# A change to a kernel

A Trainium2 kernel in Tile. Each change is traced through the code before it is run; then its result is given, and at the end why.

## The inputs

From the reference program:

~~~python
D_MODEL = 1024
BATCH = 1
SEQ = 1024
DEPTH = 2
HEAD_DIM = 64
SB_HEADS = 4
MLA_HEADS = 4
RWKV_HEADS = 8
SB_WIDTH = SB_HEADS * HEAD_DIM
MLA_WIDTH = MLA_HEADS * HEAD_DIM
RWKV_WIDTH = RWKV_HEADS * HEAD_DIM
MIX_WIDTH = SB_WIDTH + MLA_WIDTH + RWKV_WIDTH
MLA_Q_LORA = 192
MLA_KV_LORA = 128
MLA_NOPE_DIM = 64
MLA_ROPE_DIM = 32
MLA_V_DIM = HEAD_DIM
ROPE_THETA = 10000.0
RWKV_DECAY_LORA = 64
RWKV_AAA_LORA = 64
RWKV_GATE_LORA = 128
RWKV_GN_EPS = 64e-5
SB_COLS = 3 * SB_WIDTH
MLA_COLS = MLA_Q_LORA + MLA_KV_LORA + MLA_ROPE_DIM
RWKV_COLS = 3 * RWKV_WIDTH + RWKV_DECAY_LORA + RWKV_AAA_LORA + RWKV_GATE_LORA
IN_COLS = SB_COLS + MLA_COLS + RWKV_COLS
D_FF = 2816
CONV_WIDTH = 3
Q_BLOCK = 128
LN_EPS = 1e-5
RMS_EPS = 1e-6
DEEPNORM_ALPHA = (2 * DEPTH) ** 0.25
DEEPNORM_BETA = (8 * DEPTH) ** -0.25
kernel_name = "hymba_style_sb_mla_rwkv7_deepnorm_convffn"
_drawn_inputs = setup_inputs
def setup_inputs(seed: int = 0) -> dict:
    key = jax.random.key(seed)
    ks = iter(jax.random.split(key, 32))
    L = DEPTH
    def nrm(shape, scale):
        return jax.random.normal(next(ks), shape, jnp.float32) * scale
    def unif(shape, lo, hi):
        return jax.random.uniform(next(ks), shape, jnp.float32, lo, hi)
    return {
        "x": nrm((BATCH, SEQ, D_MODEL), 1.0),
        "w_in": nrm((L, D_MODEL, IN_COLS), D_MODEL ** -0.5),
        "mla_q_norm": 1.0 + nrm((L, MLA_Q_LORA), 0.02),
        "mla_w_uq": nrm((L, MLA_Q_LORA, MLA_HEADS * (MLA_NOPE_DIM + MLA_ROPE_DIM)), MLA_Q_LORA ** -0.5),
        "mla_kv_norm": 1.0 + nrm((L, MLA_KV_LORA), 0.02),
        "mla_w_ukv": nrm((L, MLA_KV_LORA, MLA_HEADS * (MLA_NOPE_DIM + MLA_V_DIM)), MLA_KV_LORA ** -0.5),
        "rwkv_mu": unif((L, RWKV_COLS), 0.0, 1.0),
        "rwkv_w0": unif((L, RWKV_WIDTH), -6.5, -1.5),
        "rwkv_w2": nrm((L, RWKV_DECAY_LORA, RWKV_WIDTH), 0.1),
        "rwkv_a0": nrm((L, RWKV_WIDTH), 0.1),
        "rwkv_a2": nrm((L, RWKV_AAA_LORA, RWKV_WIDTH), RWKV_AAA_LORA ** -0.5),
        "rwkv_g2": nrm((L, RWKV_GATE_LORA, RWKV_WIDTH), RWKV_GATE_LORA ** -0.5),
        "rwkv_k_k": 0.85 + nrm((L, RWKV_WIDTH), 0.05),
        "rwkv_k_a": 1.0 + nrm((L, RWKV_WIDTH), 0.05),
        "rwkv_r_k": nrm((L, RWKV_HEADS, HEAD_DIM), 0.1),
        "rwkv_gn_g": 1.0 + nrm((L, RWKV_WIDTH), 0.02),
        "rwkv_gn_b": nrm((L, RWKV_WIDTH), 0.02),
        "w_o": nrm((L, MIX_WIDTH, D_MODEL), MIX_WIDTH ** -0.5 * DEEPNORM_BETA),
        "ln1_g": 1.0 + nrm((L, D_MODEL), 0.02),
        "ln1_b": nrm((L, D_MODEL), 0.02),
        "ffn_w_up": nrm((L, D_MODEL, 2 * D_FF), D_MODEL ** -0.5),
        "ffn_conv_w": nrm((L, CONV_WIDTH, D_FF), CONV_WIDTH ** -0.5),
        "ffn_conv_b": nrm((L, D_FF), 0.02),
        "ffn_w_down": nrm((L, D_FF, D_MODEL), D_FF ** -0.5 * DEEPNORM_BETA),
        "ln2_g": 1.0 + nrm((L, D_MODEL), 0.02),
        "ln2_b": nrm((L, D_MODEL), 0.02),
    }
def setup_inputs(seed=0):
    import zlib
    import numpy as np
    out = dict(_drawn_inputs(seed))
    spreads = {}
    factors = {'mla_q_norm': 8.0,
     'mla_kv_norm': 8.0,
     'rwkv_w2': 8.0,
     'rwkv_a0': 7.674,
     'rwkv_k_k': 5.383,
     'rwkv_k_a': 5.048,
     'rwkv_gn_g': 8.0,
     'rwkv_gn_b': 8.0,
     'ffn_conv_b': 8.0}
    for name, (base, spread) in spreads.items():
        noise = np.random.default_rng([zlib.crc32(name.encode()), seed]).standard_normal(out[name].shape)
        drawn = base * np.exp(spread * noise) if base else spread * noise
        out[name] = __import__('jax').numpy.asarray(drawn.astype(out[name].dtype))
    for name, factor in factors.items():
        out[name] = (out[name] * factor).astype(out[name].dtype)
    return out
~~~

## The kernel

This version passes the check below. Parts that the changes do not touch are left out, as marked.

~~~python
import math
from contextlib import ExitStack
import numpy as np
import concourse.bass as bass
import concourse.tile as tile
from concourse import mybir
from concourse.masks import make_identity, make_causal_mask
F32 = mybir.dt.float32
F32R = mybir.dt.float32r
AF = mybir.ActivationFunctionType
ALU = mybir.AluOpType
AX = mybir.AxisListType
PSUM = bass.MemoryType.PSUM
DRAM = bass.MemoryType.DRAM
P = 128
S = 1024
D = 1024
L = 2
KT = D // P
NT = S // P
IN_COLS = 2912
SBQ, SBK, SBV = 0, 256, 512
CQ, CKV, KROPE = 768, 960, 1088
RW = 1120
RWKV_COLS = 1792
DFF = 2816
NF = DFF // P
C = 64
NCH = S // C
HC = NCH // 2
W2 = HC * C
ALPHA = (2 * L) ** 0.25
LN_EPS = 1e-5
RMS_EPS = 1e-6
GN_EPS = 64e-5
EC = math.exp(-0.5)
SPLIT_MLA = (0, 0)
SPLIT_STICK = (0, 4)
MLA_AHEAD = 4
STREAM_ORDER = (-3, 0, 0, 1)
Y_LAG = 2
PRIORITY = {
    "wload": 100,
    "x_transpose": 20,
    "ln_apply": -30,
    "mla_prep": -10,
    "av_store": 10,
    "rw_prep": 20,
    "rw_chain_q": 80,
    "w_transpose": -10,
    "rw_chain_y2": -60,
    "rw_chain_s": 40,
    "mix_load": -10,
}
def prioritized(f):
    off = PRIORITY[f.__name__]
    def g(self, *a, **kw):
        with self.tc.high_priority(offset=off):
            return f(self, *a, **kw)
    return g
class Body:
    def __init__(self, ctx, tc, a):
        self.ctx, self.tc, self.nc, self.a = ctx, tc, tc.nc, a
        self.n = 0
        self.ptags = {}
        self.rot = 0
        self.sq = 0
        self.sn = self.kn = 0
    def nm(self, s):
        self.n += 1
        return f"{s}_{self.n}"
    def pool(self, ctx, name, bufs=1, **kw):
        return ctx.enter_context(self.tc.tile_pool(name=self.nm(name), bufs=bufs, **kw))
    def t(self, pool, shape, tag, dt=F32, bufs=None):
        kw = {} if bufs is None else {"bufs": bufs}
        return pool.tile(shape, dt, tag=tag, name=self.nm(tag), **kw)
    def psum(self, ctx, **tags):
        ps = self.pool(ctx, "psum", space=PSUM)
        for t, (w, b) in tags.items():
            self.ptags[t] = (ps, w, b)
    def pst(self, tag):
        ps, w, b = self.ptags[tag]
        return self.t(ps, [P, w], "ps" + tag, bufs=b)
    def mm_ps(self):
        return self.pst("mm")
    def ps1(self):
        return self.pst("ps")
    def ps2(self):
        self.rot = (self.rot + 1) % 4
        return self.pst(("pa", "py", "pa", "pq")[self.rot])
    def constants(self):
        nc, ctx = self.nc, self.ctx
        self.cp = cp = self.pool(ctx, "const")
        self.dr = self.pool(ctx, "dram", space=DRAM)
        self.ident = self.t(cp, [P, P], "ident")
        make_identity(nc, self.ident)
        self.identr = self.t(cp, [P, P], "identr", F32R)
        nc.vector.tensor_copy(self.identr, self.ident)
        self.negm = self.t(cp, [P, P], "negm", F32R)
        with ExitStack() as c:
# ... lines 101 to 105 left out
        with ExitStack() as c:
# ... lines 107 to 110 left out
            nc.vector.tensor_copy(self.bonesr, b)
            nc.vector.scalar_tensor_tensor(self.cent, b, -1.0 / 64, self.ident, op0=ALU.mult, op1=ALU.add)
        self.ones = self.t(cp, [P, 1], "ones")
        nc.vector.memset(self.ones, 1.0)
# ... lines 115 to 126 left out
        pv = self.permr.rearrange("p (b h i) -> p b h i", h=2, i=16)
        iv = self.ident.rearrange("p (b h i) -> p b h i", h=2, i=16)
        nc.vector.tensor_copy(pv[:, :, 0, :], iv[:, :, 1, :])
        nc.vector.tensor_copy(pv[:, :, 1, :], iv[:, :, 0, :])
# ... lines 131 to 134 left out
    def params(self, l):
        nc, a, cp = self.nc, self.a, self.cp
        with ExitStack() as c:
# ... lines 138 to 142 left out
            for name, n in rows:
                src = a[name][l]
                if name == "rwkv_r_k":
                    src = src.rearrange("(r h) k -> r (h k)", h=2)
                else:
                    src = src.rearrange("(r p) -> r p", p=P)
                nc.sync.dma_start(r0[o : o + n, :], src)
# ... lines 150 to 159 left out
            pv = self.t(cp, [P, 2, P], f"pv{l}")
            for j, r in enumerate((r0, r1)):
                pt = self.ps1()
                nc.tensor.transpose(pt[:, :P], r, self.ident)
                nc.scalar.copy(pv[:, j, :], pt[:, :P])
            om = self.t(cp, [P, 30], f"om{l}")
            nc.vector.tensor_scalar(om[:, 0:14], pv[:, 0, 0:14], -1.0, 1.0, op0=ALU.mult, op1=ALU.add)
            ka, w0, a0 = off["rwkv_k_a"], off["rwkv_w0"], off["rwkv_a0"]
            nc.vector.tensor_scalar(om[:, 14:18], pv[:, 0, ka : ka + 4], -0.5, 1.0, op0=ALU.mult, op1=ALU.add)
            for d, o_ in ((18, ka), (22, w0), (26, a0)):
                nc.vector.tensor_scalar(om[:, d : d + 4], pv[:, 0, o_ : o_ + 4], 0.5, None, op0=ALU.mult)
        self.pv, self.off, self.om = pv, off, om
    def pp(self, name, i=0):
        c = self.off[name] + i
        return self.pv[:, 0, c : c + 1]
    def split(self, hi, lo, src, eng=None):
        self.nc.scalar.copy(hi, src)
        (eng or self.nc.vector).tensor_tensor(lo, src, hi.bitcast(F32), op=ALU.subtract)
    def mm3(self, out, lh, ll, rh, rl, start, stop):
        mm = self.nc.tensor.matmul
        mm(out, lh, rh, start=start, stop=False)
        mm(out, lh, rl, start=False, stop=False)
        mm(out, ll, rh, start=False, stop=stop)
    @prioritized
    def x_transpose(self, xt, i, tag="ps"):
        nc = self.nc
        for q in range(2):
            pt = self.pst(tag)
            for k in range(4):
                kk = 4 * q + k
                nc.tensor.transpose(pt[:, k * P : k * P + P], xt[:, kk * P : kk * P + P], self.ident)
            src = pt.rearrange("p (k t) -> p k t", t=P)
            sl = (slice(None), slice(4 * q, 4 * q + 4), slice(i * P, i * P + P))
            self.split(self.xTh[sl], self.xTl[sl], src)
    def new_xT(self, pool):
        self.xTh = self.t(pool, [P, KT, S], "xTh", F32R)
        self.xTl = self.t(pool, [P, KT, S], "xTl", F32R)
    def wtile(self, src, k=True, bufs=2):
        raw = self.t(self.wp, [P, S], "raw", bufs=2)
        hi = self.t(self.wp, [P, S], "whi" if k else "wdh", F32R, bufs=bufs)
        lo = self.t(self.wp, [P, S], "wlo" if k else "wdl", F32R, bufs=bufs)
        return raw, hi, lo
    @prioritized
    def wload(self, src, segs, eng=None):
        nc = self.nc
        raw, hi, lo = self.wtile(src)
        v = src.rearrange("(k p) c -> p k c", p=P)
        k3 = lambda t: t.rearrange("p (k c) -> p k c", c=P)
        o = 0
        for c0, n in segs:
            nc.sync.dma_start(k3(raw)[:, :, o : o + n], v[:, :, c0 : c0 + n])
            o += n
        self.split(hi, lo, raw, eng)
        return k3(hi), k3(lo)
    def proj_h(self, hi, lo, h):
        pt = self.mm_ps()
        s = slice(h * 512, h * 512 + 512)
        for k in range(KT):
            self.mm3(pt, hi[:, k, :], lo[:, k, :], self.xTh[:, k, s], self.xTl[:, k, s], k == 0, k == KT - 1)
        return pt
    def proj_copy(self, hi, lo, d):
        for h in range(2):
            self.nc.scalar.copy(d[:, h * 512 : h * 512 + 512], self.proj_h(hi, lo, h))
    def proj_T(self, hi, lo):
        pt = self.mm_ps()
        for h in range(2):
            s = slice(h * 512, h * 512 + 512)
            for k in range(KT):
                self.mm3(pt[:, s], hi[:, k, :], lo[:, k, :], self.xTh[:, k, s], self.xTl[:, k, s], k == 0, k == KT - 1)
        return pt
    def proj_sb(self, l, pool, step):
        nc, W = self.nc, self.a["w_in"][l]
        for j in range(2):
            for base, dst in ((SBQ, self.sqd), (SBK, self.skd)):
                hi, lo = self.wload(W, [(base + j * P, P)], nc.gpsimd)
                d = self.t(pool, [P, S], "pst", bufs=4)
                self.proj_copy(hi, lo, d)
                nc.sync.dma_start(dst[j], d)
                step(4)
        for j in range(2):
            hi, lo = self.wload(W, [(SBV + j * P, P)], nc.gpsimd)
            d = self.t(pool, [P, S], "pst", bufs=4)
            self.proj_copy(hi, lo, d)
            o = self.t(pool, [P, S], "pst", bufs=4)
            for q in range(2):
                pt = self.ps2()
                for i in range(4):
                    ii = 4 * q + i
                    nc.tensor.transpose(pt[:, i * P : i * P + P], d[:, ii * P : ii * P + P], self.ident)
                nc.vector.tensor_copy(o[:, q * 512 : q * 512 + 512], pt)
            step(4)
            nc.sync.dma_start(self.svd[j], o.rearrange("p (i v) -> p i v", v=P))
    def proj_mla(self, l, pool):
        nc, W = self.nc, self.a["w_in"][l]
        mc = []
        for j, segs in enumerate(([(CQ, P)], [(CQ + 128, 64), (KROPE, 64)], [(CKV, P)])):
            hi, lo = self.wload(W, segs)
            d = self.t(pool, [P, S], "pst", bufs=4)
            self.proj_copy(hi, lo, d)
            mc.append(d)
        return mc
    def proj_rw(self, l, j, pool, tag, eng=None):
        nc, W = self.nc, self.a["w_in"][l]
        hi, lo = self.wload(W, [(RW + j * P, P)], eng)
        d = self.t(pool, [P, S], tag, bufs=4 if tag == "pst" else 1)
        mu = self.pp("rwkv_mu", j)
        cl = self.t(self.cp, [P, 1], "shc", bufs=4)
        for h in range(2):
            o = h * 512
            ps = self.proj_h(hi, lo, h)
            nc.scalar.activation(d[:, o : o + 512], ps, AF.Identity, scale=self.om[:, j : j + 1])
            if h:
                nc.vector.tensor_tensor(d[:, o : o + 1], d[:, o : o + 1], cl, op=ALU.add)
            else:
                nc.vector.tensor_scalar(cl, ps[:, 511:512], mu, None, op0=ALU.mult)
            nc.vector.scalar_tensor_tensor(d[:, o + 1 : o + 512], ps[:, :511], mu, d[:, o + 1 : o + 512], op0=ALU.mult, op1=ALU.add)
        return d
    def attn_out(self, wt, nb, V, av):
        for j in range(nb):
            self.nc.tensor.matmul(av, V[:, j, :], wt[:, j, :], start=j == 0, stop=j == nb - 1)
    def pieces(self, LL):
        if LL <= 512:
            return [(0, LL)]
        n = 384 if LL == 640 else 512
        return [(0, n), (n, LL)]
    @prioritized
    def w_transpose(self, wt, w, nb, tag="av"):
        nc = self.nc
        for j0 in range(0, nb, 4):
            n = min(4, nb - j0)
            pt = self.pst(tag)
            for j in range(n):
                nc.tensor.transpose(pt[:, j * P : j * P + P], w[:, (j0 + j) * P : (j0 + j + 1) * P], self.ident)
            nc.scalar.copy(wt[:, j0 : j0 + n, :].rearrange("p a b -> p (a b)"), pt[:, : n * P])
        return wt
    def stick(self, wp, ip, hp):
        for pr in range(2):
            if hp == 0:
                self.sv = self.t(wp, [P, NT, P], "mv")
                self.nc.sync.dma_start(self.sv, self.svd[pr])
            V = self.sv
            qk = self.stick_qk(wp, pr, hp)
            for i in range(NT)[:: 1 - 2 * pr]:
                self.stick_block(i, pr, hp, qk, V, wp, ip)
                yield
    def stick_qk(self, wp, pr, hp):
        nc = self.nc
        rq, rk = (self.t(self.pp_, [P, S], "pst", bufs=4) for _ in range(2))
        hr = slice(hp * 64, hp * 64 + 64)
        for h in range(2):
            nc.sync.dma_start(rq[h * 64 : h * 64 + 64], self.sqd[pr][hr])
            nc.sync.dma_start(rk[h * 64 : h * 64 + 64], self.skd[pr][hr])
        q2, k2, kl = (self.t(wp, [P, S], f"{n}{hp}", F32R, bufs=1) for n in ("qh", "kh", "kl"))
        nc.scalar.copy(q2, rq)
        nc.scalar.copy(k2, rk)
        self.lo4(q2, rq, q2, slice(64, 128), SPLIT_STICK[pr])
        self.lo4(kl, rk, k2, slice(0, 128), SPLIT_STICK[pr])
        return q2, k2, kl
    def lo4(self, lo, src, hi, r, n):
        eng = self.nc.gpsimd if n else self.nc.vector
        w = S // max(n, 1)
        for o in range(0, S, w):
            s = slice(o, o + w)
            eng.tensor_tensor(lo[r, s], src[r, s], hi[r, s].bitcast(F32), op=ALU.subtract)
    def stick_block(self, i, pr, hp, qk, V, wp, ip):
        nc = self.nc
        mm = nc.tensor.matmul
        q2, k2, kl = qk
        nb, LL = i + 1, (i + 1) * P
        qs = slice(i * P, i * P + P)
        be = self.t(wp, [P, S], "mexp", bufs=3)
        n = self.sn = self.sn + 1
        self.kn += 1
        kp = self.kp3[self.kn % 3]
        for u, (a0, a1) in enumerate(self.pieces(LL)):
            self.sq = 1 - self.sq
            s = self.pst(("py", "pq")[self.sq])[:, : a1 - a0]
            mm(s, q2[:, qs], k2[:, a0:a1], start=True, stop=False)
            mm(s, q2[:, qs], kl[:, a0:a1], start=False, stop=True)
            nc.scalar.activation(be[:, a0:a1], s, AF.Tanh, scale=0.0625)
        self.stick_post(be, kp, i, LL, nb, n, V, hp, pr, wp)
    def stick_post(self, be, kp, i, LL, nb, n, V, hp, pr, wp):
        nc = self.nc
        dg = be[:, i * P : LL]
        nc.gpsimd.affine_select(out=dg, in_=dg, pattern=[[-1, P]], base=0, channel_multiplier=1, compare_op=ALU.is_gt, fill=-1.0)
        nc.vector.tensor_scalar(kp[:, : LL - 1], be[:, 1:LL], -0.5, 0.5, op0=ALU.mult, op1=ALU.add)
        kv = kp[:, : LL - 1][:, ::-1]
        nc.vector.tensor_tensor_scan(kv, kv, self.ones.to_broadcast([P, LL - 1]), 1.0, op0=ALU.mult, op1=ALU.mult)
        nc.vector.scalar_tensor_tensor(be[:, :LL], be[:, :LL], 1.0, kp[:, :LL], op0=ALU.add, op1=ALU.mult)
        wt = self.w_transpose(self.wt4[:, n % 6], be, nb, "pa")
        self.av_store(wt, nb, V, hp, self.mixd[pr], i, wp, "pa", 0.5)
    @prioritized
    def av_store(self, wt, nb, V, hp, dst, i, wp, tag, sc=1.0):
        nc = self.nc
        hr = slice(hp * 64, hp * 64 + 64)
        av = self.pst(tag)[:, :P]
        self.attn_out(wt, nb, V, av)
        ot = self.t(wp, [P, P], "avo", bufs=2)
        nc.scalar.mul(ot[hr], av[hr], sc)
        nc.sync.dma_start(dst[hr, i * P : i * P + P], ot[hr])
    def exact2(self, ps, st, src, tp, rows=slice(0, P)):
        hi, lo = (self.t(tp, [P, W2], n, F32R) for n in ("sh", "sl"))
        self.split(hi[rows], lo[rows], src)
        return lambda start, stop: (
            self.nc.tensor.matmul(ps, st, hi[rows], start=start, stop=False),
            self.nc.tensor.matmul(ps, st, lo[rows], start=False, stop=stop),
        )
    @prioritized
    def mla_prep(self, l, mc, kp, wp):
        nc, a = self.nc, self.a
        ip = self.ip
        wr = self.t(kp, [P, 1280], "wr")
        wh, wl = self.t(kp, [P, 1280], "wh", F32R), self.t(kp, [P, 1280], "wl", F32R)
        uq = a["mla_w_uq"][l].rearrange("k (h c) -> k h c", c=96)
        ukv = a["mla_w_ukv"][l].rearrange("k (h c) -> k h c", c=128)
        v4 = lambda t, o, n: t[:, o : o + n].rearrange("p (h c) -> p h c", h=4)
        nc.sync.dma_start(v4(wr, 0, 256), ukv[:, :, 0:64])
        nc.sync.dma_start(v4(wr, 256, 256), ukv[:, :, 64:128])
        for o, rows in ((512, slice(0, 128)), (896, slice(128, 192))):
            n = rows.stop - rows.start
            nc.sync.dma_start(v4(wr, o, 256)[:n], uq[rows, :, 0:64])
            nc.sync.dma_start(v4(wr, o + 256, 128)[:n], uq[rows, :, 64:96])
        self.split(wh[:, :896], wl[:, :896], wr[:, :896], nc.gpsimd)
        self.split(wh[0:64, 896:], wl[0:64, 896:], wr[0:64, 896:], nc.gpsimd)
        w = lambda o, n, r=P: (wh[:r, o : o + n], wl[:r, o : o + n])
        cos = self.t(kp, [P, S], "cos")
        sin = self.t(kp, [P, S], "sin")
# ... lines 387 to 389 left out
        A = self.t(ip, [P, 6, S], "Aa", F32R)
        mh, ml = [A[:, j] for j in range(3)], [A[:, 3 + j] for j in range(3)]
        def rms(js, n, gcol):
# ... lines 393 to 398 left out
            for s in halves:
                ps = self.ps2()
                for j, (q, rows) in enumerate(sqs):
                    self.exact2(ps, self.onesr[:rows, :], q[:rows, s], wp, slice(0, rows))(j == 0, j == len(sqs) - 1)
                nc.scalar.activation(r[:, s], ps, AF.Ln, scale=1.0 / n, bias=self.rmse)
            nc.scalar.activation(r, r, AF.Exp, scale=-0.5)
            for i, (j, rows) in enumerate(js):
                t = mc[j]
                nc.vector.scalar_tensor_tensor(t[:rows], t[:rows], self.pp(gcol, i)[:rows], r[:rows], op0=ALU.mult, op1=ALU.mult)
# ... lines 408 to 414 left out
        for s in halves:
            ps = self.ps2()
            self.mm3(ps, *w(768, 128), mh[0][:, s], ml[0][:, s], True, False)
            self.mm3(ps, *w(1152, 128, 64), mh[1][0:64, s], ml[1][0:64, s], False, True)
            nc.scalar.copy(qr[:, s], ps)
        for pr in range(2):
            for n, dst in (("q", self.mqd), ("k", self.mkd)):
                d = self.t(wp, [P, S], "mqk")
                for s in halves:
                    ps = self.ps2()
                    if n == "q":
                        self.mm3(ps, *w(512 + pr * P, P), mh[0][:, s], ml[0][:, s], True, False)
                        self.mm3(ps, *w(896 + pr * P, P, 64), mh[1][0:64, s], ml[1][0:64, s], False, True)
                        nc.scalar.copy(d[:, s], ps)
                    else:
                        self.mm3(ps, *w(pr * P, P), mh[2][:, s], ml[2][:, s], True, True)
                        nc.vector.tensor_copy(d[:, s], ps)
                for h in range(2):
                    nc.sync.dma_start(dst[2 * pr + h, 0:64, :], d[64 * h : 64 * h + 64, :])
        for s in halves:
            ps2 = self.ps2()
# ... lines 436 to 440 left out
        for i in range(0, NT, 2):
            V = self.t(wp, [P, 2, 256], "mvs")
            ps = self.ps2()
            for j in range(2):
                c = slice((i + j) * P, (i + j + 1) * P)
                self.mm3(ps[:, j * 256 : j * 256 + 256], mh[2][:, c], ml[2][:, c], *w(256, 256), True, True)
            nc.scalar.copy(V.rearrange("p i v -> p (i v)"), ps)
            for pr in range(2):
                nc.sync.dma_start(self.mvd[pr][:, i : i + 2], V[:, :, pr * P : pr * P + P])
        nc.vector.tensor_tensor(qr, qr, cos, op=ALU.mult)
        nc.vector.tensor_tensor(mc[1][rr], mc[1][rr], cos[rr], op=ALU.mult)
        nc.vector.tensor_tensor(qr, qr, t2, op=ALU.add)
        nc.vector.tensor_tensor(mc[1][rr], mc[1][rr], t3[rr], op=ALU.add)
        for h in range(4):
            nc.sync.dma_start(self.mqd[h, rr, :], qr[32 * h : 32 * h + 32])
            nc.sync.dma_start(self.mkd[h, rr, :], mc[1][rr])
    def mla(self, wp, hp):
        nc = self.nc
        r96 = slice(0, 96)
        for pr in range(2):
            if hp == 0:
                self.mv = self.t(wp, [P, NT, P], "mv")
                nc.sync.dma_start(self.mv, self.mvd[pr])
            V = self.mv
            rq, rk = (self.t(self.pp_, [P, S], "pst", bufs=4) for _ in range(2))
            nc.sync.dma_start(rq[r96], self.mqd[2 * pr + hp])
            nc.sync.dma_start(rk[r96], self.mkd[2 * pr + hp])
            qh, ql, kh, kl = (self.t(wp, [P, S], f"{n}{hp}", F32R, bufs=1) for n in ("qh", "ql", "kh", "kl"))
            eng = nc.gpsimd if pr else None
            for h, lo, r in ((kh, kl, rk), (qh, ql, rq)):
                nc.scalar.copy(h[r96], r[r96])
                self.lo4(lo, r, h, r96, SPLIT_MLA[pr])
            for i in range(NT)[:: 1 - 2 * pr]:
                self.mla_block(i, pr, hp, (qh[r96], ql[r96], kh[r96], kl[r96]), V, wp)
                yield
    def mla_block(self, i, pr, hp, qk, V, wp):
        nc = self.nc
        sc = 96 ** -0.5
        qh, ql, kh, kl = qk
        nb, LL = i + 1, (i + 1) * P
        qs = slice(i * P, i * P + P)
        st = self.t(wp, [P, 12], "mst", bufs=4)
        e = self.t(wp, [P, S], "mexp", bufs=3)
        pcs = self.pieces(LL)
        n = len(pcs)
        for u, (a0, a1) in enumerate(pcs):
            sp = self.pst("sc")
            s = sp[:, : a1 - a0]
            last = u == n - 1
            self.mm3(s, qh[:, qs], ql[:, qs], kh[:, a0:a1], kl[:, a0:a1], True, not last)
            if last:
                nc.tensor.matmul(sp[:, a1 - a0 - P : a1 - a0], self.identr, self.negm, start=False, stop=True)
            c = lambda o, u=u: st[:, o + u : o + u + 1]
            nc.vector.reduce_max(c(0), s, axis=AX.X)
            if u:
                nc.vector.tensor_scalar(c(2), c(0), -sc, st[:, 2:3], op0=ALU.mult, op1=ALU.min)
            else:
                nc.vector.tensor_scalar(c(2), c(0), -sc, None, op0=ALU.mult)
            nc.scalar.activation(e[:, a0:a1], s, AF.Exp, scale=sc, bias=c(2), accum_out=c(4))
        self.mla_post(st, e, pcs, n, nb, sc, pr, hp, i, V, wp)
    def mla_post(self, st, e, pcs, n, nb, sc, pr, hp, i, V, wp):
        nc = self.nc
        if n == 1:
            nc.vector.reciprocal(st[:, 6:7], st[:, 4:5])
        else:
            nc.scalar.activation(st[:, 7:8], st[:, 0:1], AF.Exp, scale=sc, bias=st[:, 3:4])
            nc.vector.scalar_tensor_tensor(st[:, 5:6], st[:, 4:5], st[:, 7:8], st[:, 5:6], op0=ALU.mult, op1=ALU.add)
            nc.vector.reciprocal(st[:, 6:7], st[:, 5:6])
        for u, (a0, a1) in enumerate(pcs):
            if u < n - 1:
                nc.vector.tensor_scalar(e[:, a0:a1], e[:, a0:a1], st[:, 7:8], st[:, 6:7], op0=ALU.mult, op1=ALU.mult)
            else:
                nc.vector.tensor_scalar(e[:, a0:a1], e[:, a0:a1], st[:, 6:7], None, op0=ALU.mult)
        self.sn += 1
        wt = self.w_transpose(self.wt4[:, self.sn % 6], e, nb)
        self.av_store(wt, nb, V, hp, self.mixd[2 + pr], i, wp, "av")
    def q2(self, tp):
        return self.t(tp, [P, W2], "q2", bufs=self.q2n)
    def q4(self, tp):
        return self.t(tp, [P, S], "q4", bufs=self.q4n)
    def bsum(self, ps, src, tp):
        hi, lo = (self.t(tp, [P, W2], "q2", F32R, bufs=self.q2n) for _ in range(2))
        self.split(hi, lo, src)
        self.nc.tensor.matmul(ps, self.bonesr, hi, start=True, stop=False)
        self.nc.tensor.matmul(ps, self.bonesr, lo, start=False, stop=True)
    @prioritized
    def rw_prep(self, ft, k, w2a2, tp):
        nc = self.nc
        fc = slice(ft * P, ft * P + P)
        om = self.om
        tw, ta = self.t(self.tpa, [P, S], "tw"), self.t(self.tpa, [P, S], "ta")
        kk = self.t(self.tpa, [P, S], "kk")
        halves = (slice(0, 512), slice(512, 1024))
        for rows, dst, o in ((slice(0, 64), tw, 22), (slice(64, 128), ta, 26)):
            for s in halves:
                ps = self.ps2()
                self.mm3(ps, w2a2[0][rows, fc], w2a2[1][rows, fc], self.lora[0][rows, s], self.lora[1][rows, s], True, True)
                nc.scalar.activation(dst[:, s], ps, AF.Tanh, scale=0.5, bias=om[:, o + ft : o + ft + 1])
        nc.scalar.activation(kk, k, AF.Square, scale=self.pp("rwkv_k_k", ft))
        for s in halves:
            ps = self.ps2()
            self.bsum(ps, kk[:, s], tp)
            nc.vector.tensor_scalar(kk[:, s], ps, 1e-12, None, op0=ALU.max)
# ... lines 544 to 547 left out
    def rw_stage1(self, ft, hf, rkv, prep, Aa, tp):
        nc = self.nc
        tk = slice(hf * W2, hf * W2 + W2)
        pr_, pk, pvv = (t[:, tk] for t in rkv)
        L_, av, kk = (t[:, tk] for t in prep)
        ps1 = self.ps2
        Vz = self.Vz[0]
# ... lines 555 to 557 left out
        G, iG = self.q2(tp), self.q2(tp)
        nc.vector.tensor_scalar(L_, L_, 1.0, None, op0=ALU.add)
        nc.vector.tensor_tensor_scan(L_, self.m01, L_, 0.0, op0=ALU.mult, op1=ALU.add)
        nc.scalar.activation(G, L_, AF.Exp, scale=-0.5 * EC)
        nc.scalar.activation(iG, L_, AF.Exp, scale=0.5 * EC)
        nc.gpsimd.tensor_copy(self.Gc[:, hf * HC : hf * HC + HC, ft], c3(G)[:, :, C - 1])
        AR = self.q4(tp).rearrange("p (a j e i) -> p a j e i", a=2, e=2, i=C)
        BK = self.q4(tp).rearrange("p (j e x i) -> p j e x i", e=2, x=2, i=C)
# ... lines 566 to 571 left out
        nc.sync.dma_start(self.ard[4 * hf : 4 * hf + 4, :, ft].rearrange("j p t -> p j t"), AR[:, 1].rearrange("p j e i -> p j (e i)"))
        nc.vector.scalar_tensor_tensor(kk, av, 1.0, kk, op0=ALU.add, op1=ALU.mult)
        for e in range(2):
            nc.vector.scalar_tensor_tensor(BK[:, :, 1 - e, 1 - e, :], kk4[:, :, e, :], 0.5, iG4[:, :, e, :], op0=ALU.mult, op1=ALU.mult)
        nc.scalar.activation(av, av, AF.Identity, scale=self.om[:, 18 + ft : 19 + ft], bias=self.om[:, 14 + ft : 15 + ft])
        nc.vector.tensor_tensor(av, av, pk, op=ALU.mult)
        for e in range(2):
            nc.vector.tensor_tensor(BK[:, :, 1 - e, e, :], pv4(av)[:, :, e, :], iG4[:, :, e, :], op=ALU.mult)
        nc.vector.scalar_tensor_tensor(av, pr_, self.pp("rwkv_r_k", ft), av, op0=ALU.mult, op1=ALU.mult)
        ps = ps1()
        self.bsum(ps, av, tp)
        bv = self.q2(tp)
        nc.vector.tensor_tensor(bv, ps, pvv, op=ALU.mult)
        nc.sync.dma_start(self.bvd[4 * hf : 4 * hf + 4, :, ft].rearrange("j p t -> p j t"), bv.rearrange("p (j t) -> p j t", t=P))
        flat = lambda t: t.rearrange("p a i -> p (a i)")
        for g in range(2):
            js = slice(2 * g, 2 * g + 2)
            RB = self.t(tp, [P, 2, 4, P], "RB", bufs=2)
            X = self.t(tp, [P, 2, 2, P], "X", bufs=2)
            pt = ps1()
            for q in range(2):
                j = 2 * g + q
                nc.tensor.transpose(pt[:, q * P : q * P + P], flat(AR[:, 0, j]), self.ident)
                nc.tensor.matmul(pt[:, (2 + q) * P : (3 + q) * P], pvv[:, j * P : j * P + P], self.cent, start=True, stop=True)
            pa = pt[:, 0:256].rearrange("p (q h k) -> p h q k", q=2, h=2)
            for h in range(2):
                nc.scalar.copy(X[:, h, :, h * C : h * C + C], pa[:, h])
            nc.scalar.copy(Vt[:, js, :], pt[:, 256:512].rearrange("p (q v) -> p q v", q=2))
            pb = ps1()
            for cc in range(4):
                nc.tensor.transpose(pb[:, cc * P : cc * P + P], flat(BK[:, 2 * g + cc // 2, cc % 2]), self.ident)
            pbv = pb.rearrange("p (c h k) -> p h c k", c=4, h=2)
            nc.scalar.copy(RB[:, :, :, C:P], pbv)
            for h in range(2):
                hr = slice(h * C, h * C + C)
                pA = ps1()
                for cc in range(4):
                    nc.tensor.matmul(pA[:, cc * P : cc * P + P], flat(BK[hr, 2 * g + cc // 2, cc % 2]), AR[hr, :, 2 * g + cc // 2, cc % 2, :], start=True, stop=True)
                pAv = pA.rearrange("p (c x) -> p c x", x=P)
                mk = self.maskA
# ... lines 612 to 614 left out
            for h in range(2):
                for q in range(2):
                    j = 2 * g + q
                    for e in range(2):
                        kr = slice(64 - 64 * e, 128 - 64 * e)
                        orow = slice(64 * e, 64 * e + 64)
                        nc.tensor.matmul(pkv[orow, h, q, :], Aa[kr, h, HC * hf + 2 * j + e, :], Vt[kr, j, h * C : h * C + C], start=True, stop=True)
            for h in range(2):
                nc.scalar.copy(X[:, h, :, C - h * C : P - h * C], pkv[:, h])
            gj = slice(4 * hf + 2 * g, 4 * hf + 2 * g + 2)
            RBv = RB.rearrange("p h (j e) x -> p h j (e x)", e=2)
# ... lines 626 to 632 left out
    def rw_inv(self, st, tp, Aa):
        nc = self.nc
        v32 = lambda t: t.rearrange("p (a b) -> p a b", b=32)
        LA = v32(self.t(tp, [P, S], "LA"))
        T = v32(self.t(tp, [P, S], "T"))
        pd = self.t(tp, [P, S], "pd")
        M = self.t(tp, [P, 16, 16], "M")
# ... lines 640 to 650 left out
        mul = lambda o, x, y: nc.vector.tensor_tensor(o, x, y, op=ALU.mult)
# ... lines 652 to 684 left out
        Z = Aa.rearrange("p h (j e) x -> p (h j) (e x)", e=2)
# ... lines 686 to 715 left out
    def rw_chain_state(self, kp):
        nc = self.nc
        self.S_ = []
        for b in range(4):
            s_ = self.t(kp, [P, 2, 2, C], f"S{b}")
            nc.gpsimd.memset(s_, 0.0)
            nc.gpsimd.tensor_copy(s_[64:128, :, 0, :], self.ident[64:128, None, 64:128].to_broadcast([64, 2, 64]))
            nc.gpsimd.tensor_copy(s_[0:64, :, 1, :], self.ident[0:64, None, 0:64].to_broadcast([64, 2, 64]))
            self.S_.append(s_)
# ... lines 725 to 741 left out
    def rw_chain_q(self, st, j, tp):
# ... lines 743 to 745 left out
        RB = self.t(self.tl, [P, 4, 2, P], "RBl", bufs=2)
        PS = self.t(self.tl, [P, 4, 2, P], "PSl", bufs=2)
# ... lines 748 to 753 left out
        QC = self.t(tp, [P, 2, 2, 2, P], "QC", bufs=2)
# ... lines 755 to 790 left out
    def rw_chain_y1(self, pY, tp):
        nc = self.nc
        yq = self.t(tp, [P, 4, C], "yq")
        vs = self.t(tp, [P, 4], "vs", bufs=Y_LAG + 1)
        py4 = pY.rearrange("p f h v -> p (f h) v")
        ys = self.t(tp, [P, 4, C], "ys", bufs=Y_LAG + 1)
        nc.scalar.copy(ys, py4)
        nc.scalar.activation(yq, ys, AF.Square)
        nc.vector.tensor_reduce(vs, yq, axis=AX.X, op=ALU.add)
        nc.vector.tensor_scalar(vs, vs, 1.0 / C, GN_EPS, op0=ALU.mult, op1=ALU.add)
        nc.gpsimd.tensor_tensor(vs, vs, self.mhalf[:, 0:4], op=ALU.pow)
        return ys, vs
# ... lines 803 to 825 left out
        st = self.t(tp, [P, 2, 6], "lst")
# ... lines 827 to 839 left out
    def bcast(self, pool, src, tag):
        t = self.t(pool, [P, D], tag)
        self.nc.sync.dma_start(t, src[None, :].to_broadcast([P, D]))
        return t
    @prioritized
    def mix_load(self, i):
        s = slice(i * P, i * P + P)
        k3 = lambda t: t.rearrange("p (k c) -> p k c", c=P)
        mr, mh, ml = (k3(t) for t in self.wtile(None))
        self.nc.sync.dma_start(mr, self.mixd.rearrange("k p t -> p k t")[:, :, s])
        self.split(mh, ml, mr)
        return mh, ml
    def oproj(self, l, wr, nxt, side, cm, other, xsrc, co, cx):
        nc, a = self.nc, self.a
        with cm:
# ... lines 855 to 887 left out
            W = a["ffn_w_up"][l]
# ... lines 889 to 895 left out
        return pre
    def proj_half(self, pt, w, h):
        s = slice(h * 512, h * 512 + 512)
        for k in range(KT):
            self.mm3(pt[:, s], w[0][:, k, :], w[1][:, k, :], self.xTh[:, k, s], self.xTl[:, k, s], k == 0, k == KT - 1)
    def wo_load(self, l, k):
        if k in (0, 1, 6, 7):
            t = self.t(self.wp, [P, D], "raw", bufs=2)
        else:
            t = self.t(self.pp_, [P, D], "pst", bufs=4)
        self.nc.sync.dma_start(t, self.a["w_o"][l][k * P : k * P + P, :])
        return t
    def ffn(self, l, side, pre):
        nc, a = self.nc, self.a
        W, Wd = a["ffn_w_up"][l], a["ffn_w_down"][l]
        with ExitStack() as c:
# ... lines 912 to 921 left out
            for f in range(NF):
# ... lines 923 to 950 left out
                G = len(group)
                if G < (4 if last else 2):
                    continue
                for i in range(NT):
# ... lines 955 to 964 left out
                    if last:
                        o = y[:, i, :]
                        self.ln_apply(o, o, gb, bb, tp)
                        for h in range(2) if i == NT - 1 else (slice(0, D),):
                            hs = slice(h * 512, h * 512 + 512) if i == NT - 1 else h
                            nc.sync.dma_start(dst[s, hs], o[:, hs])
                        outs.append((o, i))
                        if l < L - 1 and (i >= 2 or i == NT - 1):
# ... lines 973 to 977 left out
    def phase_a(self, l, side, other, lp, co, cc):
        nc, a = self.nc, self.a
        c2 = ExitStack()
        ip = self.ip = self.pool(co, "rwi", side=other)
        pp = self.pp_ = self.pool(co, "pst", side=other)
        with ExitStack() as c:
            kp = self.pool(c, "mlak", side=other)
# ... lines 985 to 989 left out
        self.q2n, self.q4n = 5, 2
        d = self.proj_rw(l, 12, pp, "pst")
        nc.scalar.activation(d[0:64, :], d[0:64, :], AF.Tanh)
        self.lora = [self.t(tpa, [P, S], f"lora{i}", F32R) for i in range(2)]
# ... lines 994 to 1006 left out
        def step(n):
            for _ in range(n):
                if inv is not None:
                    next(inv, None)
        for ft in range(4):
            eng = nc.gpsimd if ft else None
            k = self.proj_rw(l, 4 + ft, pp, "pst", eng)
            step(6)
            prep = self.rw_prep(ft, k, w2a2, tp)
            r = self.proj_rw(l, ft, pp, "pst", eng)
            step(6)
            v = self.proj_rw(l, 8 + ft, pp, "pst", eng)
            step(99)
            u = (0, 2, 4, 2)[ft]
# ... lines 1021 to 1034 left out
        for _ in ch:
# ... lines 1036 to 1038 left out
        def cstep(n):
            next(ch, None)
        self.proj_sb(l, pp, cstep)
        for _ in ch:
            pass
    def run(self):
# ... lines 1045 to 1047 left out
        self.xd = dd("xd", [S, D])
        self.mixd = dd("mixd", [KT, P, S])
        self.mqd, self.mkd = dd("mqd", [4, 96, S]), dd("mkd", [4, 96, S])
        self.mvd, self.svd = dd("mvd", [2, P, NT, P]), dd("svd", [2, P, NT, P])
# ... lines 1052 to 1057 left out
        self.wp = self.pool(self.ctx, "wst")
# ... lines 1059 to 1069 left out
            for l in range(L):
                self.params(l)
                self.prm.append((self.pv, self.off, self.om))
        for l in range(L):
            side, other = sides[l % 2], sides[1 - l % 2]
            self.pv, self.off, self.om = self.prm[l]
            xsrc = a["x"] if l == 0 else self.xd
            co, cp = ExitStack(), ExitStack()
            lp = self.pool(co, "gc", side=other)
            self.Gc = self.t(lp, [P, NCH, 4], "Gc")
            self.psum(cp, pa=(512, 2), py=(512, 1), pq=(512, 1))
            with ExitStack() as c:
                self.psum(c, mm=(512, 3))
                self.psum(c, pi=(512, 1))
                cc = ExitStack()
                self.phase_a(l, side, other, lp, co, cc)
            cx.close()
            cm = ExitStack()
            self.wq = self.pool(cm, "wq", side=side)
            with ExitStack() as c:
                self.psum(c, sc=(512, 2), av=(512, 2))
                aw = self.pool(c, "attn", bufs=2, side=side)
                ms = [self.mla(aw, hp) for hp in range(2)]
                self.wt4 = self.t(self.ip, [P, 6, NT, P], "Aa")
                self.kp3 = [self.t(self.ip, [P, S], n) for n in ("LA", "T", "pd")]
                for t in self.kp3:
                    nc.gpsimd.memset(t, 0.0)
                for _ in range(MLA_AHEAD):
                    next(ms[0])
                cc.close()
                self.w0h = self.t(self.wq, [P, 2, D], "w0h", F32R)
                self.w0l = self.t(self.wq, [P, 2, D], "w0l", F32R)
                aw3 = self.pool(c, "attn3", bufs=2, side=other)
                st = [self.stick(aw3, self.ip, hp) for hp in range(2)]
                seq = sorted([(t + o, n, g) for n, (g, o) in enumerate(zip((ms[0], st[0], ms[1], st[1]), STREAM_ORDER)) for t in range(17)], key=lambda x: x[:2])
                for _, _, g in seq:
                    next(g, None)
                nxt = self.mix_load(NT - 1)
                wr = [self.wo_load(l, k) for k in range(6)]
                for k in range(2):
                    self.split(self.w0h[:, k], self.w0l[:, k], wr[k], nc.gpsimd)
            cp.close()
            with ExitStack() as c:
                self.psum(c, ps=(512, 2), mt=(512, 2))
                self.psum(c, mm=(S, 2))
                cx = ExitStack()
                pre = self.oproj(l, wr, nxt, side, cm, other, xsrc, co, cx)
                self.ffn(l, side, pre)
        cx.close()
_INS = ['x', 'w_in', 'mla_q_norm', 'mla_w_uq', 'mla_kv_norm', 'mla_w_ukv', 'rwkv_mu', 'rwkv_w0', 'rwkv_w2', 'rwkv_a0', 'rwkv_a2',
        'rwkv_g2', 'rwkv_k_k', 'rwkv_k_a', 'rwkv_r_k', 'rwkv_gn_g', 'rwkv_gn_b', 'w_o', 'ln1_g', 'ln1_b', 'ffn_w_up', 'ffn_conv_w',
        'ffn_conv_b', 'ffn_w_down', 'ln2_g', 'ln2_b']
def rope_consts():
    inv = (1.0 / (np.float32(10000.0) ** (np.arange(0, 32, 2, dtype=np.float32) / np.float32(32)))).astype(np.float32)
    ang = (np.arange(S, dtype=np.float32)[None, :] * inv[:, None]).astype(np.float32)
    c, s = np.cos(ang).astype(np.float32), np.sin(ang).astype(np.float32)
    return np.tile(np.concatenate([c, c]), (4, 1)), np.tile(np.concatenate([-s, s]), (4, 1))
def build(tc, a):
    with ExitStack() as ctx:
        Body(ctx, tc, a).run()
def kernel(**inputs):
# ... lines 1131 to 1136 left out
    for n, v in named.items():
        arrays[f"in_{n}_dram"] = v
        a[n] = nc.dram_tensor(f"in_{n}_dram", v.shape, mybir.dt.from_np(v.dtype), kind="ExternalInput").ap()
    a["x"] = a["x"][0]
    out = nc.dram_tensor("out_0_dram", (1, S, D), F32, kind="ExternalOutput").ap()
# ... lines 1142 to 1147 left out
~~~

## The check

Each version is built for the chip and then run in the instruction-level simulator with its race detector on. The run must end, and the outputs must be finite and agree with the reference within bounds. A version can fail by a data race, a semaphore race, a deadlock, NaN or inf, wrong values, a read of memory that it has not written, or a refusal by the build. The simulator fills memory that was never written with NaN and refuses most reads of bytes that still belong to an earlier tile. Tile gives a tile its slot at its first write; tiles of one tag take their slots in the order in which the code first writes them, while other ready work may be reordered; a deadlock over slots is found when the kernel is built.

## Change 1, to the kernel above

~~~diff
--- before.py
+++ after.py
@@ -37,14 +37,15 @@
 SPLIT_MLA = (0, 0)
 SPLIT_STICK = (0, 4)
 MLA_AHEAD = 4
-STREAM_ORDER = (-3, 0, 0, 1)
+STREAM_ORDER = (-2, 0, -2, 1)
 Y_LAG = 2
 PRIORITY = {
     "wload": 100,
     "x_transpose": 20,
     "ln_apply": -30,
     "mla_prep": -10,
-    "av_store": 10,
+    "stick_out": 10,
+    "mla_out": 10,
     "rw_prep": 20,
     "rw_chain_q": 80,
     "w_transpose": -10,
@@ -66,6 +67,7 @@
         self.rot = 0
         self.sq = 0
         self.sn = self.kn = 0
+        self.pairs = {}
     def nm(self, s):
         self.n += 1
         return f"{s}_{self.n}"
@@ -274,9 +276,15 @@
                 nc.vector.tensor_scalar(cl, ps[:, 511:512], mu, None, op0=ALU.mult)
             nc.vector.scalar_tensor_tensor(d[:, o + 1 : o + 512], ps[:, :511], mu, d[:, o + 1 : o + 512], op0=ALU.mult, op1=ALU.add)
         return d
-    def attn_out(self, wt, nb, V, av):
-        for j in range(nb):
-            self.nc.tensor.matmul(av, V[:, j, :], wt[:, j, :], start=j == 0, stop=j == nb - 1)
+    def attn_out(self, wt, bnds, V, hp, av):
+        hc = slice(hp * 64, hp * 64 + 64)
+        last = None
+        for u, (b0, b1) in enumerate(bnds):
+            for j in range(b0, b1):
+                m = self.nc.tensor.matmul(av[:, u * 64 : u * 64 + 64], wt[:, j, :], V[:, j, hc], start=j == b0, stop=j == b1 - 1)
+                if last is not None and j == b0:
+                    self.tc.add_manual_dep(m.ins, last.ins.name, mybir.DependencyInfo(mybir.DependencyClass.NoSync, mybir.DependencyReason.DATA), reason="one accumulation at a time in a bank")
+                last = m
     def pieces(self, LL):
         if LL <= 512:
             return [(0, LL)]
@@ -347,16 +355,30 @@
         nc.vector.tensor_tensor_scan(kv, kv, self.ones.to_broadcast([P, LL - 1]), 1.0, op0=ALU.mult, op1=ALU.mult)
         nc.vector.scalar_tensor_tensor(be[:, :LL], be[:, :LL], 1.0, kp[:, :LL], op0=ALU.add, op1=ALU.mult)
         wt = self.w_transpose(self.wt4[:, n % 6], be, nb, "pa")
-        self.av_store(wt, nb, V, hp, self.mixd[pr], i, wp, "pa", 0.5)
+        self.stick_out(wt, nb, V, hp, pr, i, wp)
     @prioritized
-    def av_store(self, wt, nb, V, hp, dst, i, wp, tag, sc=1.0):
-        nc = self.nc
-        hr = slice(hp * 64, hp * 64 + 64)
-        av = self.pst(tag)[:, :P]
-        self.attn_out(wt, nb, V, av)
-        ot = self.t(wp, [P, P], "avo", bufs=2)
-        nc.scalar.mul(ot[hr], av[hr], sc)
-        nc.sync.dma_start(dst[hr, i * P : i * P + P], ot[hr])
+    def stick_out(self, wt, nb, V, hp, pr, i, wp):
+        av = self.pst("pa")
+        self.attn_out(wt, [(0, nb)], V, hp, av)
+        ot = self.pair_tile(("s", pr, i), wp)
+        self.nc.scalar.mul(ot[:, hp * 64 : hp * 64 + 64], av[:, 0:64], 0.5)
+        self.pair_store(("s", pr, i), self.mixd[pr], i, wp, "pa")
+    def pair_tile(self, key, wp):
+        if key not in self.pairs:
+            self.pairs[key] = [self.t(wp, [P, P], "avo", bufs=4), 0]
+        return self.pairs[key][0]
+    def pair_store(self, key, dst, i, wp, tag):
+        nc = self.nc
+        pair = self.pairs[key]
+        pair[1] += 1
+        if pair[1] < 2:
+            return
+        del self.pairs[key]
+        pt = self.pst(tag)[:, :P]
+        nc.tensor.transpose(pt, pair[0], self.ident)
+        o = self.t(wp, [P, P], "avt", bufs=2)
+        nc.scalar.copy(o, pt)
+        nc.sync.dma_start(dst[:, i * P : i * P + P], o)
     def exact2(self, ps, st, src, tp, rows=slice(0, P)):
         hi, lo = (self.t(tp, [P, W2], n, F32R) for n in ("sh", "sl"))
         self.split(hi[rows], lo[rows], src)
@@ -499,21 +521,27 @@
             nc.scalar.activation(e[:, a0:a1], s, AF.Exp, scale=sc, bias=c(2), accum_out=c(4))
         self.mla_post(st, e, pcs, n, nb, sc, pr, hp, i, V, wp)
     def mla_post(self, st, e, pcs, n, nb, sc, pr, hp, i, V, wp):
-        nc = self.nc
+        self.sn += 1
+        wt = self.w_transpose(self.wt4[:, self.sn % 6], e, nb)
+        self.mla_out(wt, st, pcs, n, sc, V, pr, hp, i, wp)
+    @prioritized
+    def mla_out(self, wt, st, pcs, n, sc, V, pr, hp, i, wp):
+        nc = self.nc
+        av = self.pst("av")
+        self.attn_out(wt, [(a0 // P, a1 // P) for a0, a1 in pcs], V, hp, av)
+        ot = self.pair_tile(("m", pr, i), wp)
+        hc = slice(hp * 64, hp * 64 + 64)
         if n == 1:
             nc.vector.reciprocal(st[:, 6:7], st[:, 4:5])
+            nc.scalar.mul(ot[:, hc], av[:, 0:64], st[:, 6:7])
         else:
             nc.scalar.activation(st[:, 7:8], st[:, 0:1], AF.Exp, scale=sc, bias=st[:, 3:4])
             nc.vector.scalar_tensor_tensor(st[:, 5:6], st[:, 4:5], st[:, 7:8], st[:, 5:6], op0=ALU.mult, op1=ALU.add)
             nc.vector.reciprocal(st[:, 6:7], st[:, 5:6])
-        for u, (a0, a1) in enumerate(pcs):
-            if u < n - 1:
-                nc.vector.tensor_scalar(e[:, a0:a1], e[:, a0:a1], st[:, 7:8], st[:, 6:7], op0=ALU.mult, op1=ALU.mult)
-            else:
-                nc.vector.tensor_scalar(e[:, a0:a1], e[:, a0:a1], st[:, 6:7], None, op0=ALU.mult)
-        self.sn += 1
-        wt = self.w_transpose(self.wt4[:, self.sn % 6], e, nb)
-        self.av_store(wt, nb, V, hp, self.mixd[2 + pr], i, wp, "av")
+            nc.vector.tensor_tensor(st[:, 7:8], st[:, 7:8], st[:, 6:7], op=ALU.mult)
+            nc.scalar.mul(ot[:, hc], av[:, 64:128], st[:, 6:7])
+            nc.vector.scalar_tensor_tensor(ot[:, hc], av[:, 0:64], st[:, 7:8], ot[:, hc], op0=ALU.mult, op1=ALU.add)
+        self.pair_store(("m", pr, i), self.mixd[2 + pr], i, wp, "av")
     def q2(self, tp):
         return self.t(tp, [P, W2], "q2", bufs=self.q2n)
     def q4(self, tp):
@@ -1094,8 +1122,8 @@
                 self.kp3 = [self.t(self.ip, [P, S], n) for n in ("LA", "T", "pd")]
                 for t in self.kp3:
                     nc.gpsimd.memset(t, 0.0)
-                for _ in range(MLA_AHEAD):
-                    next(ms[0])
+                for t in range(MLA_AHEAD):
+                    next(ms[t % 2])
                 cc.close()
                 self.w0h = self.t(self.wq, [P, 2, D], "w0h", F32R)
                 self.w0l = self.t(self.wq, [P, 2, D], "w0l", F32R)
~~~

### Trace

1. Hunks in order.
- `STREAM_ORDER` becomes (-2, 0, -2, 1): MLA streams run level, stick unchanged.
- `PRIORITY` swaps `av_store` for `stick_out` and `mla_out`; `self.pairs` is a new dict.
- `attn_out` swaps the matmul operands, writes 64 columns per piece into one bank, and adds a manual dependency.
- `stick_out`, `pair_tile`, `pair_store`: tag "avo" 2 to 4 bufs, new tag "avt", one transpose and one 128-row store per head pair, PSUM tags "pa"/"av".
- `mla_post`/`mla_out`: normalisation moves after the value matmul, using `st` columns 4 to 7.
- `run`: prelude alternates `ms[0]`, `ms[1]`.

2. Names. The decorator reads `PRIORITY[f.__name__]`; both new functions have entries. Calls match: `stick_out(wt, nb, V, hp, pr, i, wp)` and `mla_out(wt, st, pcs, n, sc, V, pr, hp, i, wp)`. All printed callers of `attn_out` and `av_store` are replaced. The names resolve.

3. Stream order. The prelude gives ms0 b0, ms1 b0, ms0 b1, ms1 b1. `ms[1]` reads `self.mv` only after `ms[0]` has set it. In the sorted loop, times -2 to 14 give ms0 then ms1 at each time. The ninth block of ms0 replaces `self.mv` with the pr = 1 tile; ms1 takes its own ninth step later in the same time, so its local `V` is the right pair. With 2 + 17 calls each generator ends; `next(g, None)` absorbs the surplus. For stick, st0 runs one time ahead of st1, as before.

4. Matmul shape. `wt[:, j, :]` is [key, query] as stationary, `V[:, j, hc]` is [key, 64] as moving. The result is [128 queries, 64 values], contracted over keys: `lhsT.T @ rhs`. Both are F32 SBUF tiles, and the output starts at partition 0 in a one-bank tile. For i = 0, bounds are (0,1). For i = 4, pieces (0,384),(384,640) give (0,3),(3,5). For i = 7, (0,4),(4,8). `pieces` returns at most two, so columns 0:64 and 64:128 suffice.

5. Does the second group's start harm the first? The Trainium skill's PSUM page says `first_mm` clears written bits across the bank, keeping data, and that two open groups must not both use it. Here group 0 must be complete before group 1 starts. The code calls `add_manual_dep(m.ins, last.ins.name, ...)` at j == b0 of the second piece, where `last` is the final matmul of group 0. The signature is (from_inst, to_inst.name), and `issue_after` describes an edge to the earlier instruction from the later one; so `m` follows `last`. Within a group, same-column accesses order the matmuls. The PSUM page also says matmuls start and complete in program order, so a NoSync edge is enough on TensorE. Group 0 data survives the clearing and is only read afterwards.

6. Softmax algebra. For n = 2, column 2 is -sc·m0, column 3 is min(-sc·m1, column 2), and columns 4, 5 are the two sums. Column 7 = exp(sc·m0 + col3), at most 1. Column 5 becomes s0·c7 + s1, column 6 its reciprocal, column 7 is then c7·c6. Output is av1·c6 + av0·c7, which equals the old scaling of `e` before the matmul. For n = 1, column 6 = 1/col4 scales columns 0:64. Every column is written before use. For stick, 0.5 remains the factor.

7. Operand legality. `nc.scalar.mul(ot[:, hc], av[...], st[:, 6:7])` has a [P,1] multiplier where the old call had a constant; the ScalarE page allows scale as a [128,1] pointer. Whether the wrapper forwards it is not printed, which leaves a small risk. The `scalar_tensor_tensor` has one PSUM tensor, `av`, and one SBUF tensor, `ot`; one PSUM input is legal for VectorE. All tiles start at partition 0.

8. Are `av` readers racing the PE or one another? ACT reads columns 64:128 after group 1 has written them, and group 0 came earlier on the PE. VectorE reads columns 0:64 but also reads `ot`, written by that ACT op, so it follows it. Tile generates those waits and also serialises two engines in a bank. No unordered pair remains.

9. Pair contents. hp 0 writes columns 0:64 and hp 1 columns 64:128 of the same tile, keyed by (kind, pr, i). On the second arrival the transpose of [query, 128] gives [value, query], rows hp·64 + v, matching the former `dst[hr, ...]` rows. The store goes to `mixd[pr]` or `mixd[2 + pr]`. The full tile is written before the transpose, and the key is deleted, so layer 1 starts clean. `mix_load(NT - 1)` comes after every generator is finished; Tile tracks the DRAM tile.

10. Could "avo" slots deadlock? A pair tile is held until its partner block. MLA: ms0 block t then ms1 block t, one open pair. Stick: at time t st0 opens t before st1 closes t-1, two open. The pools differ (`aw`, `aw3`), each with 4 slots. A fifth allocation therefore always waits on a pair whose remaining work is earlier in code. At pr change, st0 opens (1,7) while (0,7) is open: still two.

11. PSUM tag order. "av" per block: one or two transposes, `av`, then possibly the pair transpose, with 2 slots. The pair transpose needs `ot`, whose producers read an earlier `av`; nothing in it needs a later tile of the tag. "pa" is the same. "mst" has 4 slots and a longer life, but its last reader precedes the next blocks in code; "mexp" is released sooner than before. No cycle appears.

12. `wt4` rotation is still `sn % 6`, one increment per block; overlapping slices are tracked. In the prelude, ms1 takes `pst` slots three and four of four, `qh1` and the rest have their own tags.

13. Space. Each attention pool grows by 2·512 for "avo" plus 2·512 for "avt", 2 KiB per partition. The totals depend on left-out lines of `phase_a` and `run`, so no sum is formed.

14. Weighing. No fault was established. The riskiest new access is the second accumulation in an occupied bank, which follows the first on the PE. Residual risks are space, and the pointer multiplier. The forecast is a pass.

Verdict before the run: it passes the check (chance of passing: 82 in 100).

### Result

The version passed the check. It also gave the right result on a Trainium2 chip.

## Why change 1 passed

A near version deadlocked:

~~~text
DeadlockException: Deadlock detected!
Tile avo_856_5046 (needed by I-5048, InstActivation from kernel.py::536) is waiting for a slot of tag 'avo' of pool 'attn_821' (bufs=3); all of that tag's slots are held by avo_838_4980, avo_844_5000, avo_850_5022.
Tile psav_872_5113 (needed by I-5114, InstMatmult from kernel.py::300) is waiting for a slot of tag 'psav' of pool 'psum_820' (bufs=2); all of that tag's slots are held by psav_855_5041, psav_866_5083.
Tile mst_884_5180 (needed by I-5186, InstTensorReduce from kernel.py::516) is waiting for a slot of tag 'mst' of pool 'attn_821' (bufs=4); all of that tag's slots are held by mst_851_5025, mst_860_5057, mst_868_5096, mst_876_5137.
[cut]
~~~

From that version to this one:

~~~diff
--- before.py
+++ after.py
@@ -38,5 +38,5 @@
 SPLIT_STICK = (0, 4)
 MLA_AHEAD = 4
-STREAM_ORDER = (-3, 0, 0, 1)
+STREAM_ORDER = (-2, 0, -2, 1)
 Y_LAG = 2
 PRIORITY = {
@@ -366,5 +366,5 @@
     def pair_tile(self, key, wp):
         if key not in self.pairs:
-            self.pairs[key] = [self.t(wp, [P, P], "avo", bufs=3), 0]
+            self.pairs[key] = [self.t(wp, [P, P], "avo", bufs=4), 0]
         return self.pairs[key][0]
     def pair_store(self, key, dst, i, wp, tag):
@@ -1123,6 +1123,6 @@
                 for t in self.kp3:
                     nc.gpsimd.memset(t, 0.0)
-                for _ in range(MLA_AHEAD):
-                    next(ms[0])
+                for t in range(MLA_AHEAD):
+                    next(ms[t % 2])
                 cc.close()
                 self.w0h = self.t(self.wq, [P, 2, D], "w0h", F32R)
~~~

The place most likely to break is the head-pair tile "avo". Block hp 0 opens it in `pair_tile`, and it stays held until block hp 1 of the same pair runs the transpose in `pair_store`. The rule, from the code and the message: the slots must cover every pair open before its partner comes in code order, or the partner must still get the other slots it needs, such as those of 'psav', while the later pairs wait.

In the near version `next(ms[0])` ran four times before any `ms[1]` block, opening four pairs with `bufs=3`. The message fits: avo_838, avo_844 and avo_850 hold all slots of 'avo' in attn_821 and avo_856 waits; counted with `nm` from attn_821, these are the first four hp 0 pairs. The psav and mst waits follow behind it. `STREAM_ORDER` (-3, 0, 0, 1) then gave `ms[0]` four more blocks before the first of `ms[1]`, eight pairs open in all, so four slots alone would not cover that order (not run).

Here `next(ms[t % 2])` and (-2, 0, -2, 1) put each `ms[1]` block directly after its `ms[0]` block among the MLA blocks: one open pair. Stick, one step apart, opens two in its own pool.

In the passing kernel before the change, `av_store` wrote and stored `ot` within one block, so this lead held no slot. `add_manual_dep` asks that the two accumulations in one bank stay in order.

The trace in hindsight. Step 10 decided it: its counts, one open MLA pair and two open stick pairs against four slots, recount correctly, and step 3 supplies the interleaving they rest on. Step 10 did not say how many pairs the old order would hold. The result settles the open doubts of steps 7 and 13: the `[P, 1]` multiplier in `nc.scalar.mul` is accepted and the pools fit. Step 13 rightly declined a sum, since lines of `phase_a` and `run` are left out. The slot numbers for `pst` in step 12 are a guess from rotation, not shown by a printed line.

To carry over. When a tile is made to wait for a second producer in another interleaved stream, count how many such tiles the code order opens before their partners, preludes included, and compare that with the tag's `bufs`.
